# A change to a kernel

A Trainium2 kernel in Tile. Each change is traced through the code before it is run; then its result is given, and at the end why.

## The inputs

From the reference program:

~~~python
D_MODEL = 1024
BATCH = 1
SEQ = 512
DEPTH = 1
GRID_W = 64
NA_HEADS = 16
NA_HEAD_DIM = 64
ATTN_W = NA_HEADS * NA_HEAD_DIM
WIN_R = 8
WIN_C = 16
SSD_EXPAND = 2
D_INNER = SSD_EXPAND * D_MODEL
SSD_HEAD_DIM = 64
SSD_HEADS = D_INNER // SSD_HEAD_DIM
SSD_GROUPS = 8
HEADS_PER_GROUP = SSD_HEADS // SSD_GROUPS
D_STATE = 128
CONV_K = 5
CHUNK = 128
CONV_CH = D_INNER + 2 * SSD_GROUPS * D_STATE
NORM_GROUP = D_INNER // SSD_GROUPS
D_FF = 4 * D_MODEL
N_BRANCH = 2
N_IN = 3 * ATTN_W + D_INNER + CONV_CH + 2 * SSD_HEADS + N_BRANCH * D_MODEL
DN_ALPHA = (2 * DEPTH) ** 0.25
DN_BETA = (8 * DEPTH) ** -0.25
LN_EPS = 1e-5
RMS_EPS = 1e-5
kernel_name = "hybrid_natten_ssd_deepnorm_encoder"
~~~

The reference program's inputs, by name, type and shape:

~~~text
x: float32 [1, 512, 1024]
ln0_g: float32 [1024]
ln0_b: float32 [1024]
w_in: float32 [1, 1024, 11328]
conv_w: float32 [1, 5, 4096]
conv_b: float32 [1, 4096]
a_log: float32 [1, 2, 32]
dt_bias: float32 [1, 2, 32]
d_skip: float32 [1, 32]
ssd_norm_w: float32 [1, 2048]
rpb: float32 [1, 16, 15, 31]
w_attn_br: float32 [1, 1024, 1024]
w_ssd_br: float32 [1, 2048, 1024]
b_gate: float32 [1, 2048]
w_o: float32 [1, 1024, 1024]
ln1_g: float32 [1, 1024]
ln1_b: float32 [1, 1024]
w_ff1: float32 [1, 1024, 4096]
w_ff2: float32 [1, 4096, 1024]
ln2_g: float32 [1, 1024]
ln2_b: float32 [1, 1024]
~~~

## The kernel

This version passes the check below. Parts that the changes do not touch are left out, as marked.

~~~python
import heapq
import random
from contextlib import ExitStack
import numpy as np
import concourse.bass as bass
import concourse.tile as tile
from concourse import mybir
from concourse._compat import with_exitstack
F32 = mybir.dt.float32
F32R = mybir.dt.float32r
I32 = mybir.dt.int32
AF = mybir.ActivationFunctionType
ALU = mybir.AluOpType
PSUM = bass.MemoryType.PSUM
DRAM = bass.MemoryType.DRAM
P = 128
S = 512
D = 1024
NT = S // P
KD = D // P
D_INNER = 2048
D_FF = 4096
NH = 16
HD = 64
GW = 64
G = 8
HPG = 4
SH = 32
CT = 32
OFF_Q, OFF_K, OFF_V, OFF_Z = 0, 1024, 2048, 3072
OFF_X, OFF_B, OFF_C, OFF_DT, OFF_G = 5120, 7168, 8192, 9216, 9280
ALPHA = 2.0 ** 0.25
EPS = 1e-5
RPB_W = 48
BANKS = {"mm": 2, "tr": 2, "cb": 1, "yd": 1, "so": 2}
PC_CW = 0
PC_CB = PC_CW + CT * 5
PC_BG = PC_CB + CT
PC_NW = PC_BG + 16
# ... lines 40 to 43 left out
PC_N = PC_B1 + KD
CC_ID = 0
CC_TF = 128
CC_TB = 256
CC_MI = 384
CC_M0 = 640
CC_N = 896
NUDGES = ((265225, 0.01), (410045, 0.001), (566648, 0.0005), (745606, 0.0005), (658272, 0.001), (17203, 0.0005),
          (943025, 0.0005), (429358, 0.001), (235890, 0.0005), (366213, 0.001))
XN_ENG = (("DVE", "DVE"),) * 4
LN0_BANKS = (("tr", "tr", "yd", "so"), ("tr", "tr", "yd", "tr"))
WDT = ("DVE", 0.66)
W0_ENG = lambda nc: (nc.gpsimd, nc.vector, nc.gpsimd, nc.vector)
HMB_ENG = (("ACT", "DVE") * 4, ("DVE",) * KD)
class Plan:
    LAT = {"PE": 0.18, "DVE": 0.06, "ACT": 0.06, "POOL": 0.06, "SP": 0.0}
    TABLE = 1.28
    def __init__(self, tags):
        self.tags, self.ops, self.tiles = tags, [], {}
    class Tile:
        def __init__(self, plan, name, tag, make):
            self.name, self.tag, self.make, self.ap, self.users = name, tag, make, None, []
            plan.tiles[name] = self
        def __call__(self):
            if self.ap is None:
                self.ap = self.make()
            return self.ap
    def tile(self, name, tag, pool, shape, dtype):
        return Plan.Tile(self, name, tag, lambda: pool.tile(shape, dtype, tag=tag, bufs=self.tags[tag],
                                                            name=name))
    def have(self, name, tag, ap):
        t = Plan.Tile(self, name, tag, None)
        t.ap = ap
        return t
    def op(self, engine, us, fn, r=(), w=(), lock=False, table=None, filler=False, at=0.0):
        self.ops.append(dict(i=len(self.ops), e=engine, us=us, fn=fn, r=list(r), w=list(w), lock=lock,
                             table=table, filler=filler, at=at))
    def order(self, nudges=()):
# ... lines 82 to 101 left out
            o["tiles"] = sorted({k[0] for k in o["r"] + o["w"] if k[0] in self.tiles})
            for t in o["tiles"]:
# ... lines 104 to 139 left out
        left = {t: len(u) for t, u in users.items()}
        held = set()
# ... lines 142 to 150 left out
        ready_at = [o["at"] for o in ops]
        waiting = [i for i in range(n) if not deg[i]]
        ready = {e: [] for e in engines}
        for i in waiting:
# ... lines 155 to 170 left out
                for x in ops[i]["tiles"]:
# ... lines 172 to 185 left out
                    for x in o["tiles"]:
# ... lines 187 to 198 left out
                for x in o["tiles"]:
# ... lines 200 to 227 left out
        at = {i: p for p, i in enumerate(order)}
        pred = [set(p) for p in self.pred]
        slots = {g: [None] * c for g, c in self.tags.items()}
        for i in order:
            for x in ops[i]["tiles"]:
# ... lines 233 to 247 left out
        for _ in range(n):
# ... lines 249 to 275 left out
    def issue(self):
        for i in self.order(NUDGES):
            self.ops[i]["fn"]()
@with_exitstack
def encoder_layer(ctx, tc, x, w_in, w_attn_br, w_ssd_br, w_o, w_ff1, w_ff2, pcols, rows64,
                  d_skip, ln_rows, rpb_pad, consts, lmask, out, dbg=None):
    nc = tc.nc
    def dump(name, ap):
        if dbg is not None and name in dbg:
            nc.sync.dma_start(dbg[name], ap)
    cp = ctx.enter_context(tc.tile_pool(name="cp", bufs=1))
    wp = ctx.enter_context(tc.tile_pool(name="wp", bufs=2))
    dp = ctx.enter_context(tc.tile_pool(name="dp", bufs=1, space=DRAM))
    psx = ctx.enter_context(tc.tile_pool(name="psx", bufs=1, space=PSUM))
    def split_weights(parts, nk, ncol, name, hi, lo, eng=nc.vector, pool=None, after=None):
        st = (pool or wp).tile([P, nk, ncol], F32, tag="ws", name=f"ws_{name}")
        c = 0
        for src, r0, c0, n in parts:
            nc.sync.dma_start(
                st[:, :, c : c + n],
                src[r0 : r0 + nk * P, c0 : c0 + n].rearrange("(k p) c -> p k c", p=P),
            )
            c += n
        hk = nk // 2
        for i, k in enumerate((slice(0, hk), slice(hk, nk))):
            with tc.issue_after(after[i]) if after else ExitStack():
                nc.scalar.activation(hi[:, k], st[:, k], AF.Copy)
            (eng[i] if isinstance(eng, tuple) else eng).tensor_tensor(out=lo[:, k], in0=st[:, k], in1=hi[:, k].bitcast(F32),
                              op=ALU.subtract)
        return hi, lo
    def weights(parts, nk, ncol, name, eng=nc.vector, pool=None, after=None):
        hi = (pool or wp).tile([P, nk, ncol], F32R, tag="wh", name=f"wh_{name}")
        lo = (pool or wp).tile([P, nk, ncol], F32R, tag="wl", name=f"wl_{name}")
        return split_weights(parts, nk, ncol, name, hi, lo, eng, pool, after)
    def mm3(o, lh, ll, rh, rl, start, stop):
        nc.tensor.matmul(o, lh, rh, start=start, stop=False)
        nc.tensor.matmul(o, ll, rh, start=False, stop=False)
        nc.tensor.matmul(o, lh, rl, start=False, stop=stop)
    def rsqrt(pool, v, n, name, keep=None, eng=nc.vector):
        vh = pool.tile([P, n], F32, tag="rs_v", bufs=2, name=f"rs_v_{name}")
        eng.tensor_scalar(out=vh, in0=v, scalar1=EPS, scalar2=None, op0=ALU.add)
        vn = pool.tile([P, n], F32, tag="rs_n", bufs=2, name=f"rs_n_{name}")
        eng.tensor_scalar(out=vn, in0=vh, scalar1=-0.5, scalar2=None, op0=ALU.mult)
        y = pool.tile([P, n], F32, tag="rs_y", bufs=2, name=f"rs_y_{name}") if keep is None else keep
        eng.tensor_scalar(out=y.bitcast(I32), in0=vh.bitcast(I32), scalar1=-0.5,
                                scalar2=float(0x5F3759DF), op0=ALU.mult, op1=ALU.add)
        t = pool.tile([P, n], F32, tag="rs_t", bufs=2, name=f"rs_t_{name}")
        for _ in range(3):
# ... lines 324 to 336 left out
    def layer_norm_core(pool, src, dst, name, keep=None):
        st = pool.tile([P, 2, 6], F32, tag="ln_st", bufs=2, name=f"ln_st_{name}")
        for j in range(2):
            nc.vector.bn_stats(st[:, j, :], src[:, j * 512 : (j + 1) * 512])
        mv, y = keep or (pool.tile([P, 2], F32, tag="ln_mv", bufs=2, name=f"ln_mv_{name}"), None)
        nc.vector.bn_aggr(mv, st)
        r = rsqrt(pool, mv[:, 1:2], 1, name, y)
        nc.vector.tensor_scalar(out=dst, in0=src, scalar1=mv[:, 0:1], scalar2=r, op0=ALU.subtract,
                                op1=ALU.mult)
    hpool = tc.tile_pool(name="hT", bufs=1, reuse_waits="tile")
    xpool = hpool.__enter__()
    hTh = xpool.tile([P, KD, S], F32R, name="hTh")
    hTl = xpool.tile([P, KD, S], F32R, name="hTl")
    ysacc = xpool.tile([P, KD, S], F32, name="ysacc")
    gc = tc.tile_pool(name="gc", bufs=1, reuse_waits="tile")
    gcp = gc.__enter__()
    sb = tc.tile_pool(name="sb", bufs=1, reuse_waits="tile")
    sbp = sb.__enter__()
    ge = tc.tile_pool(name="ge", bufs=1, side="right", reuse_waits="tile")
    gep = ge.__enter__()
    cst = cp.tile([P, CC_N], F32, name="cst")
    pc = cp.tile([P, PC_N], F32, name="pc")
# ... lines 359 to 361 left out
    ones = gcp.tile([P, P], F32, name="ones")
    nc.vector.memset(ones, 1.0)
    eps = cp.tile([P, 1], F32, name="eps")
    nc.vector.memset(eps, EPS)
    warm = cp.tile([P, 1], F32, name="warm")
    nc.scalar.activation(warm, eps, AF.Sqrt)
    def to_channels(xn, t0, nt, gcol, bcol, dsth, dstl, pool, name):
        for k in range(KD):
            tp = psx.tile([P, nt, P], F32, tag="tr", bufs=BANKS["tr"], name=f"tp_{name}_{k}")
            for t in range(nt):
                nc.tensor.transpose(tp[:, t, :], xn[t][:, k * P : (k + 1) * P], ident)
            v = pool.tile([P, nt * P], F32, tag="tc_v", bufs=2, name=f"tc_{name}_{k}")
            nc.scalar.activation(v, tp, AF.Identity, bias=pc[:, bcol + k : bcol + k + 1],
                                 scale=pc[:, gcol + k : gcol + k + 1])
            sl = slice(t0 * P, (t0 + nt) * P)
            nc.vector.tensor_copy(dsth[:, k, sl], v)
            nc.vector.tensor_tensor(out=dstl[:, k, sl], in0=v, in1=dsth[:, k, sl].bitcast(F32),
                                    op=ALU.subtract)
    def project(ps, w, col, width=P):
        wh, wl = w
        for k in range(KD):
            mm3(ps, wh[:, k, col : col + width], wl[:, k, col : col + width], hTh[:, k, :],
                hTl[:, k, :], k == 0, k == KD - 1)
    def by_dir(t, c, g):
        return t[:, c, :].rearrange("p (d h) -> p d h", d=2)[:, :, g * HPG : (g + 1) * HPG]
# ... lines 387 to 391 left out
    def bank(name, tag, shape):
        return plan.tile(name, tag, psx, shape, F32)
    def local(name, tag, shape, dtype=F32):
        return plan.tile(name, tag, sbp, shape, dtype)
    def slab(name, parts, nk, ncol, engs):
        ws = plan.tile(f"ws_{name}", "ws", wp, [P, nk, ncol], F32)
        wh = plan.tile(f"wh_{name}", "wh", wp, [P, nk, ncol], F32R)
        wl = plan.tile(f"wl_{name}", "wl", wp, [P, nk, ncol], F32R)
        c = 0
        keys = []
        for j, (src, r0, c0, n) in enumerate(parts):
# ... lines 403 to 409 left out
        for i, (k, eng) in enumerate(zip((slice(0, hk), slice(hk, nk)), engs)):
# ... lines 411 to 416 left out
        return wh, wl
    def load(key, us, dst, source, at=0.0):
        op("SP", us, lambda: nc.sync.dma_start(dst() if callable(dst) else dst, source),
           r=() if key[0] in (xts[0].name, xts[1].name) else [("behind", 0)], w=[key], at=at)
    xts = [plan.tile(f"xt{t}", "bc", sbp, [P, D], F32) for t in range(NT)]
    xns = [plan.tile(f"xn{t}", "gt", gep, [P, D], F32) for t in range(NT)]
    def load_x(t):
        load((xts[t].name, 0), 1.5, xts[t], x[t * P : (t + 1) * P, :],
             4.6 if t > 1 else 0.0)
# ... lines 426 to 433 left out
    sts = [gcp.tile([P, 2, 6], F32, name=f"ln0_st{t}") for t in range(NT)]
    mv = cp.tile([P, NT, 2], F32, name="ln0_mv")
    rs = cp.tile([P, NT, 2], F32, name="ln0_rs")
    lv = gcp.tile([P, NT, 2], F32, name="ln0_v")
# ... lines 438 to 454 left out
        def newton(pr=pr, vh=vh, nv=nv, y=y):
            v_.reciprocal(y, vh)
            v_.tensor_tensor(out=vh, in0=y, in1=y, op=ALU.mult)
            v_.tensor_tensor(out=vh, in0=vh, in1=nv, op=ALU.mult)
            v_.scalar_tensor_tensor(out=y, in0=vh, scalar=1.5, in1=y, op0=ALU.add, op1=ALU.mult)
            v_.scalar_tensor_tensor(out=rs[:, pr, 1], in0=mv[:, pr, 0], scalar=-1.0, in1=y,
                                    op0=ALU.mult, op1=ALU.mult)
# ... lines 462 to 473 left out
    ws_dt = plan.tile("ws_dt", "cv", sbp, [P, KD, 64], F32)
    wh_dt = plan.tile("wh_dt", "cv", sbp, [P, KD, 64], F32R)
    wl_dt = plan.tile("wl_dt", "cv", sbp, [P, KD, 64], F32R)
# ... lines 477 to 484 left out
    nb0 = gcp.tile([P, KD], F32, name="nb0")
    op("DVE", 0.1, lambda: v_.tensor_scalar(out=nb0, in0=pc[:, PC_B0 : PC_B0 + KD], scalar1=-1.0,
                                            scalar2=None, op0=ALU.mult), r=[("pc", 0)], w=[("nb0", 0)])
    for half in range(2):
# ... lines 489 to 492 left out
                def f_tp(t=t, i=i, tpx=tpx, xn=xns[2 * half + t]):
                    for k in (2 * i, 2 * i + 1):
                        nc.tensor.transpose(tpx()[:, k % 2, t, :], xn()[:, k * P : (k + 1) * P], ident)
                op("PE", 0.25, f_tp, r=[(xns[2 * half + t].name, i // 2), ("ident", 0)],
                   w=[(tpx.name, t)])
        for k in range(KD):
# ... lines 499 to 504 left out
            hb_ = plan.tile(f"hmb{half}_{k}", "t1", sbp, [P, 2, 256], F32)
# ... lines 506 to 527 left out
    r64 = gcp.tile([P, 2, 64], F32, name="r64")
    load(("r64", 0), 0.2, r64, rows64.partition_broadcast(P), 5.0)
    msk = gcp.tile([P, HPG, P], I32, name="msk")
    load(("msk", 0), 0.8, msk, lmask, 5.0)
    dsk = gcp.tile([P, SH], F32, name="dsk")
    load(("dsk", 0), 0.1, dsk, d_skip.partition_broadcast(P), 5.0)
    dt = gcp.tile([P, NT, 64], F32, name="dt")
    amd = gcp.tile([P, NT, 64], F32, name="amd")
    eacs = gcp.tile([P, NT, 64], F32, name="eacs")
    dec = gcp.tile([P, NT, 64], F32, name="dec")
    wst = gcp.tile([P, NT, 64], F32, name="wst")
    ea = gcp.tile([P, 64], F32, name="ea")
    acs_d = dp.tile([G, NT, 2, HPG, P], F32, name="acs_d")
    dtT = plan.tile("dtT", "t2", sbp, [P, 2, 256], F32)
    acsT = plan.tile("acsT", "t2", sbp, [P, 2, 256], F32)
    tpd = bank("tp_dt", "tr", [P, NT, 64])
    scr = plan.tile("dts", "hst", sbp, [P, NT, 2, 256], F32)
    f2 = "p c h -> p (c h)"
    def s64(i):
        return scr().rearrange("p a b f -> p (a b) f")[:, i, :].rearrange("p (c h) -> p c h", c=NT)
    def flat(i):
        return scr().rearrange("p a b f -> p (a b) f")[:, i, :]
    XB, AB, RR, SS, PP, AD = range(6)
    def vop(us, f, r, w, lock=True):
        op("DVE", us, f, r=[(scr.name, q) if isinstance(q, int) else q for q in r],
           w=[(scr.name, q) if isinstance(q, int) else q for q in w], lock=lock)
    def aop(us, f, r, w, table=None):
        op("ACT", us, f, r=[(scr.name, q) if isinstance(q, int) else q for q in r],
           w=[(scr.name, q) if isinstance(q, int) else q for q in w], table=table)
    aop(0.6, lambda: a_.activation(dtT()[:64].rearrange("p a b -> p (a b)"), dtps()[:64], AF.Copy),
        [(dtps.name, 0), (dtps.name, 1)], [(dtT.name, 0)])
    def f_tpd():
        for c in range(NT):
            nc.tensor.transpose(tpd()[:, c, :], dtT()[:64, c // 2, (c % 2) * P : (c % 2 + 1) * P],
                                ident[:64, :64])
# ... lines 563 to 604 left out
    def f_pcs():
        nc.tensor.matmul(pcs()[:, 0, :, 0:32], tri_f, s64(AD)[:, :, 0:32], start=True, stop=True)
        nc.tensor.matmul(pcs()[:, 0, :, 32:64], tri_b, s64(AD)[:, :, 32:64], start=True, stop=True)
        nc.tensor.matmul(pcs()[:, 1], ones, s64(AD), start=True, stop=True)
# ... lines 609 to 611 left out
        def f_acsT(d=d, tri=tri, pt=pt):
            for c in range(NT):
                nc.tensor.matmul(pt()[:32, c * P : (c + 1) * P], s64(AD)[:, c, 32 * d : 32 * d + 32],
                                 tri, start=True, stop=True)
# ... lines 616 to 630 left out
    def project_ops(ps, w, col, half=None):
        wh, wl = w
        sl = slice(0, S) if half is None else slice(half * 256, (half + 1) * 256)
        hk = (0, 1) if half is None else (half,)
        for k in range(KD):
            op("PE", 0.69 if half is None else 0.37, lambda k=k: mm3(
                ps()[:, sl], wh()[:, k, col : col + P], wl()[:, k, col : col + P], hTh[:, k, sl],
                hTl[:, k, sl], k == 0, k == KD - 1),
               r=[(wh.name, k // 4), (wl.name, k // 4)] + [(n, k, q) for n in ("hTh", "hTl") for q in hk],
               w=[(ps.name, half or 0)], filler=True)
    def conv(g, i, ps, ct):
        acc = local(f"cv{g}_{i}", "cv", [P, S])
        def tap(j):
            return pc[:, PC_CW + ct * 5 + j : PC_CW + ct * 5 + j + 1]
# ... lines 645 to 672 left out
    def group_slabs(g):
        wb = slab(f"bc{g}", [(w_in, 0, OFF_B + g * P, P), (w_in, 0, OFF_C + g * P, P)], KD, 256,
                  (nc.gpsimd, nc.gpsimd) if g else W0_ENG(nc)[:2])
        wx = slab(f"x{g}", [(w_in, 0, OFF_X + g * 256, 256)], KD, 256,
                  (nc.gpsimd, nc.gpsimd) if g else W0_ENG(nc)[2:])
        return wb, wx
    def z_project(g):
        wh, wl = slab(f"z{g}", [(w_in, 0, OFF_Z + g * 256, 256)], KD, 256, (nc.gpsimd, nc.gpsimd))
# ... lines 681 to 686 left out
                    def mms(k=k, j=j, c=c, ps=ps):
                        for q in (k, k + 1):
                            mm3(ps()[:, j, :], hTh[:, q, c], hTl[:, q, c], wh()[:, q, :], wl()[:, q, :],
                                q == 0, q == KD - 1)
# ... lines 691 to 697 left out
    def of_pairs(t, g, a, step):
        v = t.rearrange("p c (d h) -> p (c d) h", d=2)[:, :, g * HPG : (g + 1) * HPG]
        return v[:, two(a, step)].unsqueeze(3).to_broadcast([P, 2, HPG, HD])
    def two(a, step):
        e = a + 2 * step
        return slice(a, e if e >= 0 else None, step)
    def heads(t):
        return t.rearrange("p d (h q) -> p d h q", h=HPG)
    def ssd(g, bT, cT, x0, x1):
# ... lines 707 to 710 left out
        def f_tpb():
            for c in range(NT):
                nc.tensor.transpose(tpb()[:, c, :], bT()[:, c * P : (c + 1) * P], ident)
# ... lines 714 to 716 left out
        cb = bank(f"cb{g}", "cb", [P, NT, P])
        def f_cb():
            for c in range(NT):
                sl = slice(c * P, (c + 1) * P)
                nc.tensor.matmul(cb()[:, c, :], bT()[:, sl], cT()[:, sl], start=True, stop=True)
# ... lines 722 to 725 left out
            def f_tpx(c2=c2, tpx=tpx):
                for j in range(2):
                    for i in range(2):
                        c = 2 * c2 + j
                        nc.tensor.transpose(tpx()[:, j, i * P : (i + 1) * P],
                                            xT[i]()[:, c * P : (c + 1) * P], ident)
# ... lines 732 to 743 left out
        def f_coef():
            nc.vector.tensor_tensor(out=coef(), in0=dt[:, :, 32 + g * HPG : 32 + (g + 1) * HPG],
                                    in1=cbd().unsqueeze(2).to_broadcast([P, NT, HPG]), op=ALU.mult)
            nc.vector.tensor_tensor(out=coef(), in0=coef(),
                                    in1=dsk[:, hs].unsqueeze(1).to_broadcast([P, NT, HPG]), op=ALU.add)
        op("DVE", 0.36, f_coef, r=[("dt", 0), ("dsk", 0)] + [(cbd.name, c) for c in range(NT)], w=[(coef.name, 0)], lock=True)
        hst = local(f"hst{g}", "hst", [P, NT, 2, 256])
        def hst8():
            return hst().rearrange("p c d f -> p (c d) f")
        def weighted(c, ds):
            xw = local(f"xw{g}_{c}", "xw", [P, 2, 256])
            def f(c=c, ds=ds):
                x4 = xtok()[:, c, :].rearrange("p (h q) -> p h q", h=HPG)
                if len(ds) == 2:
                    nc.gpsimd.tensor_tensor(
                        out=heads(xw()), in0=x4.unsqueeze(1).to_broadcast([P, 2, HPG, HD]),
                        in1=of_pairs(wst, g, 2 * c, 1), op=ALU.mult)
                else:
                    d = ds[0]
                    nc.gpsimd.tensor_tensor(
                        out=xw()[:, d, :].rearrange("p (h q) -> p h q", h=HPG), in0=x4,
                        in1=by_dir(wst, c, g)[:, d, :].unsqueeze(2).to_broadcast([P, HPG, HD]),
                        op=ALU.mult)
# ... lines 767 to 778 left out
        for step, (src, dst, si, di) in enumerate((((2, 3), (4, -1), (2, 5), (4, 3)),
                                                   ((4, -1), (6, -5), (4, 3), (6, 1)))):
# ... lines 781 to 794 left out
        for c2 in range(2):
            cs = slice(2 * c2, 2 * c2 + 2)
            yd = bank(f"yd{g}_{c2}", "yd", [P, 2, 256])
            for c in (2 * c2, 2 * c2 + 1):
# ... lines 799 to 811 left out
                op("DVE", 0.69, lambda c=c, bc=bc: nc.vector.tensor_tensor(
                    out=bc()[:, 1], in0=bc()[:, 1], in1=cb()[:, c : c + 1, :].to_broadcast([P, HPG, P]),
                    op=ALU.mult), r=[(bc.name, 1), (cb.name, 0)], w=[(bc.name, 1)])
                def f_yd(c=c, bc=bc, yd=yd):
                    for h in range(HPG):
                        nc.tensor.matmul(yd()[:, c % 2, h * HD : (h + 1) * HD], bc()[:, 1, h, :],
                                         xtok()[:, c, h * HD : (h + 1) * HD], start=True, stop=True)
# ... lines 819 to 833 left out
                def f_t1(c=c, d0=d0, d1=d1, ds=ds, yo=yo, t1=t1):
                    if len(ds) == 2:
                        ea4 = of_pairs(eacs, g, 2 * c, 1)
                    else:
                        ea4 = by_dir(eacs, c, g)[:, d0:d1, :].unsqueeze(3).to_broadcast(
                            [P, 1, HPG, HD])
                    nc.vector.tensor_tensor(out=heads(t1()[:, d0:d1]), in0=heads(yo()[:, d0:d1]),
                                            in1=ea4, op=ALU.mult)
# ... lines 842 to 864 left out
        def small(w, f, *r):
            op("POOL", 0.29, f, r=[(rt[n].name, 0) for n in r], w=[(rt[w].name, 0)], lock=True)
# ... lines 867 to 878 left out
        for _ in range(3):
# ... lines 880 to 895 left out
            def f_tpy(i=i, tpy=tpy):
                for c in range(NT):
                    nc.tensor.transpose(tpy()[:, c, :], yz()[:, c, i * P : (i + 1) * P], ident)
# ... lines 899 to 908 left out
        wh, wl = slab(f"sbr{g}", [(w_ssd_br, g * 256, 0, D)], 2, D, SBR_ENG)
# ... lines 910 to 924 left out
    def merge_gates(d2, br):
        wg = weights([(w_in, 0, OFF_G + br * D + d2 * 256, 256)], KD, 256, f"g{d2}_{br}")
        gt = gep.tile([P, 2, S], F32, tag="gt", bufs=4, name=f"gt{d2}_{br}")
        for j in range(2):
            d = 2 * d2 + j
            ps = psx.tile([P, S], F32, tag="mm", bufs=BANKS["mm"], name=f"ps_g{d}_{br}")
            project(ps, wg, j * P)
            nc.scalar.activation(gt[:, j, :], ps, AF.Sigmoid,
                                 bias=pc[:, PC_BG + br * KD + d : PC_BG + br * KD + d + 1])
        return gt
    def gate_ops(d2, br):
        wg = slab(f"g{d2}_{br}", [(w_in, 0, OFF_G + br * D + d2 * 256, 256)], KD, 256,
                  (nc.vector, nc.vector))
        gt = plan.tile(f"gt{d2}_{br}", "gt", gep, [P, 2, S], F32)
# ... lines 939 to 947 left out
    SBR_ENG = (nc.gpsimd, nc.gpsimd)
# ... lines 949 to 968 left out
    apool = tc.tile_pool(name="ap", bufs=1, reuse_waits="tile")
    app = apool.__enter__()
    aT = app.tile([P, KD, S], F32, tag="aT", name="aT")
    vpool = tc.tile_pool(name="vp", bufs=1, reuse_waits="tile")
    vpp = vpool.__enter__()
    vhl = vpp.tile([P, 4, NH // 2, 4, HD], F32R, name="vhl")
    hb = tc.tile_pool(name="hb", bufs=1, reuse_waits="tile")
    hbp = hb.__enter__()
    hBh = hbp.tile([P, KD, S], F32R, name="hBh")
    hBl = hbp.tile([P, KD, S], F32R, name="hBl")
    blk = "p (r b j) -> p b r j"
    for k in range(KD):
        for src, dst in ((hTh, hBh), (hTl, hBl)):
            nc.vector.tensor_copy(dst[:, k, :].rearrange("p (b r j) -> p b r j", r=8, b=4),
                                  src[:, k, :].bitcast(F32).rearrange(blk, r=8, b=4))
    for s in range(2):
        pss = [psx.tile([P, 512], F32, tag=tag, bufs=BANKS[tag], name=f"ps_v{s}_{b}")
               for b, tag in enumerate(("so", "tr", "so", "tr"))]
        for k0 in (0, 4):
# ... lines 988 to 1001 left out
    at = tc.tile_pool(name="at", bufs=1, reuse_waits="tile")
    atp = at.__enter__()
    klz = atp.tile([P, 2, S], F32R, name="klz")
    nc.gpsimd.memset(klz.bitcast(F32), 0.0)
    def q_views(src, dst):
        s3 = src.rearrange("p (r c) -> p r c", r=8)[:, ::-1, :]
        s4 = s3[:, :, 8:56].rearrange("p r (m i) -> p m r i", m=3)
        return ([(s4[:, m, :, ::-1], dst[:, m + 1]) for m in range(3)]
                + [(s3[:, :, 56:64][:, :, ::-1], dst[:, 0, :, 8:16]),
                   (s3[:, :, 0:8][:, :, ::-1], dst[:, 0, :, 0:8])])
    for pr in range(NH // 2):
        wqk = weights([(w_in, 0, OFF_Q + pr * P, P), (w_in, 0, OFF_K + pr * P, P)], KD, 256, f"qk{pr}")
        psq = psx.tile([P, S], F32, tag="mm", bufs=BANKS["mm"], name=f"ps_q{pr}")
        project(psq, wqk, 0)
        qf = atp.tile([P, S], F32, tag="qf", name=f"qf{pr}")
        nc.scalar.activation(qf, psq, AF.Copy, scale=0.125)
        qs = atp.tile([P, 2, 4, 8, 16], F32R, tag="qs", name=f"qs{pr}")
        halves = (slice(0, HD), slice(HD, P))
# ... lines 1020 to 1025 left out
        psk = psx.tile([P, S], F32, tag="mm", bufs=BANKS["mm"], name=f"ps_k{pr}")
        project(psk, wqk, P)
        kf = atp.tile([P, S], F32, tag="kf", name=f"kf{pr}")
        nc.scalar.activation(kf, psk, AF.Copy)
        kh = atp.tile([P, 2, S], F32R, tag="kh", name=f"kh{pr}")
# ... lines 1031 to 1035 left out
        for hh in range(2):
# ... lines 1037 to 1039 left out
            raw = atp.tile([P, 8, 32], F32, tag="raw", bufs=2, name=f"raw{h}")
# ... lines 1041 to 1045 left out
            bias = atp.tile([P, 2, 2, 8, 16], F32, tag="bias", name=f"bias{h}")
            for half in range(2):
                nc.gpsimd.tensor_tensor(
                    out=bias[:, 0, half], in0=raw[:, :, half * 16 : half * 16 + 16],
                    in1=cst[:, CC_MI + half * P : CC_MI + (half + 1) * P].rearrange(
                        "p (r j) -> p r j", r=8), op=ALU.add)
                nc.gpsimd.tensor_tensor(
                    out=bias[:, 1, half], in0=raw[:, :, (1 - half) * 16 : (1 - half) * 16 + 16],
                    in1=cst[:, CC_M0 + half * P : CC_M0 + (half + 1) * P].rearrange(
                        "p (r j) -> p r j", r=8), op=ALU.add)
            sc = atp.tile([P, 4, 256], F32, tag="sc", bufs=2, name=f"sc{h}")
            mx = atp.tile([P, 4], F32, tag="mx", bufs=2, name=f"mx{h}")
            sums = atp.tile([P, 4], F32, tag="sums", bufs=2, name=f"sums{h}")
            for m2 in range(2):
                pss = psx.tile([P, 2, 256], F32, tag="so", bufs=BANKS["so"], name=f"pss{h}_{m2}")
                for j in range(2):
                    m = 2 * m2 + j
                    bsl = slice(m - 1, m + 1) if m else slice(0, 4, 3)
                    nc.tensor.matmul(pss[:, j, :], qs[:, hh, m], kh_g[:, bsl], start=True, stop=False)
                    nc.tensor.matmul(pss[:, j, :], qs[:, hh, m], kl_g[:, bsl], start=False,
                                     stop=True)
                for j in range(2):
                    m = 2 * m2 + j
                    nc.vector.tensor_tensor_reduce(
                        out=sc[:, m, :], in0=pss[:, j, :],
                        in1=bias[:, 1 if m == 0 else 0].rearrange("p a r j -> p (a r j)"), scale=1.0,
                        scalar=-3.0e38, op0=ALU.add, op1=ALU.max, accum_out=mx[:, m : m + 1])
            nc.vector.tensor_scalar(out=mx, in0=mx, scalar1=-1.0, scalar2=None, op0=ALU.mult)
# ... lines 1074 to 1081 left out
            for b2 in range(2):
                tp = psx.tile([P, 2, 2, P], F32, tag="tr", bufs=BANKS["tr"], name=f"tp_p{h}_{b2}")
# ... lines 1084 to 1090 left out
                pth = atp.tile([P, 2, 2, P], F32R, tag="pth", bufs=3, name=f"pth{h}_{b2}")
                ptl = atp.tile([P, 2, 2, P], F32R, tag="ptl", bufs=3, name=f"ptl{h}_{b2}")
                nc.scalar.activation(pth, tp, AF.Copy)
                nc.vector.tensor_tensor(out=ptl, in0=tp, in1=pth.bitcast(F32), op=ALU.subtract)
                pts.append((pth, ptl))
            po = psx.tile([P, 4, P], F32, tag="yd", bufs=BANKS["yd"], name=f"po{h}")
            def pv(b, w0, nw, m0, start, stop):
                th, tl = (t[:, b % 2, w0 : w0 + nw, :] for t in pts[b // 2])
                v = vhl[:, b, pr, 2 * hh : 2 * hh + 2, :]
                nc.tensor.matmul(po[:, m0 : m0 + nw, :], v, th, start=start, stop=False)
                nc.tensor.matmul(po[:, m0 : m0 + nw, :], v, tl, start=False, stop=stop)
# ... lines 1102 to 1106 left out
            low = atp.tile([P, 4, P], F32, tag="low", name=f"low{h}")
            nc.scalar.activation(low[hp], po[HD - hh * HD : P - hh * HD], AF.Copy)
            pov, lov = (t[hp].rearrange("p m (r i) -> p m r i", r=8) for t in (po, low))
            for (dv, sv), (_, lv) in zip(q_views(aT[hp, pr, :], pov), q_views(aT[hp, pr, :], lov)):
# ... lines 1111 to 1115 left out
    agp = tc.tile_pool(name="ag", bufs=1, reuse_waits="tile")
    ag = agp.__enter__()
    aTh = ag.tile([P, KD, S], F32R, name="aTh")
    aTl = ag.tile([P, KD, S], F32R, name="aTl")
    for k in range(KD):
        ins = nc.scalar.activation(aTh[:, k], aT[:, k], AF.Copy)
        nc.vector.tensor_tensor(out=aTl[:, k], in0=aT[:, k], in1=aTh[:, k].bitcast(F32),
                                op=ALU.subtract)
    ya = app.tile([P, KD, S], F32, tag="aT", name="ya")
    for d2 in range(4):
        wa = weights([(w_attn_br, 0, d2 * 256, 256)], KD, 256, f"abr{d2}",
                     nc.vector if d2 else nc.gpsimd,
                     after=(ins.ins, ins.ins) if d2 == 1 else None)
        for j in range(2):
            d = 2 * d2 + j
            ps = psx.tile([P, S], F32, tag="mm", bufs=BANKS["mm"], name=f"ps_abr{d}")
            for k in range(KD):
                mm3(ps, wa[0][:, k, j * P : (j + 1) * P], wa[1][:, k, j * P : (j + 1) * P],
                    aTh[:, k, :], aTl[:, k, :], k == 0, k == KD - 1)
            nc.scalar.activation(ya[:, d, :], ps, AF.Copy)
    agp.__exit__(None, None, None)
    rx0 = tc.tile_pool(name="rx0", bufs=1, side="right", reuse_waits="tile")
    rx0p = rx0.__enter__()
    rows0 = rx0p.tile([P, 2, D], F32, name="rows0")
    def first_norm(t, xt, eng):
        nc.sync.dma_start(xt, x[t * P : (t + 1) * P, :])
        mean, rstd = ln0[t]
        eng.tensor_scalar(out=xt, in0=xt, scalar1=mean, scalar2=rstd, op0=ALU.subtract,
                                op1=ALU.mult)
        eng.tensor_tensor(out=xt, in0=xt, in1=rows0[:, 0, :], op=ALU.mult)
        eng.tensor_tensor(out=xt, in0=xt, in1=rows0[:, 1, :], op=ALU.add)
        return xt
    gp = tc.tile_pool(name="gp", bufs=1, side="right", reuse_waits="tile")
    gpp = gp.__enter__()
    mgh = gpp.tile([P, KD, S], F32R, name="mgh")
    mgl = gpp.tile([P, KD, S], F32R, name="mgl")
    for d2 in range(4):
# ... lines 1153 to 1155 left out
        for j in range(2):
            d = 2 * d2 + j
            g0, g1 = ga[:, j, :], gs[:, j, :]
            nc.gpsimd.tensor_tensor(out=g1, in0=g1, in1=ysacc[:, d, :], op=ALU.mult)
            nc.vector.tensor_tensor(out=g0, in0=ya[:, d, :], in1=g0, op=ALU.mult)
            nc.vector.tensor_tensor(out=g0, in0=g0, in1=g1, op=ALU.add)
            nc.scalar.activation(mgh[:, d, :], g0, AF.Copy)
            nc.vector.tensor_tensor(out=mgl[:, d, :], in0=g0, in1=mgh[:, d, :].bitcast(F32),
                                    op=ALU.subtract)
        if d2 == 0:
            for i in range(2):
                nc.sync.dma_start(rows0[:, i, :], ln_rows[i].partition_broadcast(P))
        if d2 == 2:
            h0 = {t: first_norm(t, rx0p.tile([P, D], F32, name=f"xr{t}"), nc.vector)
                  for t in range(2)}
    def row(i):
        r = gep.tile([P, D], F32, tag="gt", bufs=4, name=f"row{i}")
        nc.sync.dma_start(r, ln_rows[i].partition_broadcast(P))
        return r
    row1 = [row(2), row(3)]
# ... lines 1176 to 1178 left out
    fp = ctx.enter_context(tc.tile_pool(name="fp", bufs=1, reuse_waits="tile"))
    h1Th = fp.tile([P, KD, S], F32R, tag="h1Th", name="h1Th")
    h1Tl = fp.tile([P, KD, S], F32R, tag="h1Tl", name="h1Tl")
    acc = [fp.tile([P, D], F32, name=f"acc{t}") for t in range(NT)]
    h0.update({t: first_norm(t, acc[t], nc.gpsimd) for t in (2, 3)})
    w3p = ctx.enter_context(tc.tile_pool(name="w3", bufs=1, reuse_waits="tile"))
    ep = tc.tile_pool(name="ep", bufs=1, reuse_waits="tile")
    epp = ep.__enter__()
    wo_pool = tc.tile_pool(name="wo", bufs=1, reuse_waits="tile")
    wop = wo_pool.__enter__()
    def ff1_half(w1, j, ps, half):
        c = slice(half * 256, (half + 1) * 256)
        for k in range(KD):
            mm3(ps[:, c], w1[0][:, k, j * P : (j + 1) * P], w1[1][:, k, j * P : (j + 1) * P],
                h1Th[:, k, c], h1Tl[:, k, c], k == 0, k == KD - 1)
    def third(pool, name, shape=[P, KD, 256]):
        return [pool.tile(shape, F32R, tag=n, name=f"{n}_{name}") for n in ("wh3", "wl3")]
    wos = []
    for s in range(4):
        part = [(w_o, 0, s * 256, 256)]
        wos.append(weights(part, KD, 256, f"o{s}") if s < 2 else split_weights(
            part, KD, 256, f"o{s}", *third(wop if s == 2 else w3p, f"o{s}")))
    for t2 in range(2):
        toks = (2 * t2, 2 * t2 + 1)
        for s in range(4):
            cs = slice(s * 256, (s + 1) * 256)
            wo = wos[s]
            tag = ("mm", "so")[s % 2]
            pss = {t: psx.tile([P, 256], F32, tag=tag, bufs=BANKS[tag], name=f"ps_o{t}_{s}")
                   for t in toks}
            for k in range(KD):
                for t in toks:
                    ts_ = slice(t * P, (t + 1) * P)
                    mm3(pss[t], mgh[:, k, ts_], mgl[:, k, ts_], wo[0][:, k, :], wo[1][:, k, :],
                        k == 0, k == KD - 1)
# ... lines 1214 to 1216 left out
        if t2:
            early = []
            for s in range(2):
                w1 = weights([(w_ff1, 0, s * 256, 256)], KD, 256, f"f1_0_{s}")
                for j in range(2):
                    tag = ("so", "yd", "cb", "so")[2 * s + j]
                    ps = psx.tile([P, S], F32, tag=tag, bufs=BANKS[tag], name=f"ps_f1_0_{2 * s + j}")
                    ff1_half(w1, j, ps, 0)
# ... lines 1225 to 1232 left out
    ffp = ctx.enter_context(tc.tile_pool(name="ffp", bufs=1, reuse_waits="tile"))
    NQ = D_FF // D
    blocks = ffp.tile([P, 2, 2, 4, 256], F32R, tag="gl", bufs=1, name="blocks")
    pairs = [(blocks[:, i, 0], blocks[:, i, 1]) for i in range(2)]
    turn = [0]
    def ff2(ps, t, wh, wl, k0):
        ts_ = slice(t * P, (t + 1) * P)
        for k in range(4):
            mm3(ps, gh[:, k0 + k, ts_], gl[:, k0 + k, ts_], wh[:, k, :], wl[:, k, :],
                k0 + k == 0, k0 + k == KD - 1)
    def ff2_strassen(fq, r2):
        w = [ffp.tile([P, KD, 512], F32, tag="wr", bufs=2, name=f"w2r_{fq}_{n}") for n in range(2)]
        for n in range(2):
            for i in range(2):
                r0 = fq * D + i * 512
                nc.sync.dma_start(
                    w[n][:, 4 * i : 4 * i + 4, :],
                    w_ff2[r0 : r0 + 512, n * 512 : (n + 1) * 512].rearrange("(k p) c -> p k c", p=P))
        b = {(i, n): w[n][:, 4 * i : 4 * i + 4, :] for i in range(2) for n in range(2)}
        a = {(m, i): r2[:, 4 * i : 4 * i + 4, m * 256 : (m + 1) * 256] for m in range(2)
             for i in range(2)}
        halves = (slice(0, 2), slice(2, 4))
        def total(dst, x, y, op, eng):
            for d, k in zip(dst, halves):
                eng.tensor_tensor(out=d, in0=x[:, k], in1=y[:, k], op=op)
            return dst
        def split(hi, lo, src):
            for x, k in zip(src, halves):
                nc.scalar.activation(hi[:, k], x, AF.Copy)
                nc.vector.tensor_tensor(out=lo[:, k], in0=x, in1=hi[:, k].bitcast(F32),
                                        op=ALU.subtract)
            return hi, lo
        def cut(x):
            return [x[:, k] for k in halves]
        def left(name, x, y=None, op=ALU.add):
            hi, lo = pairs[turn[0] % len(pairs)]
            turn[0] += 1
            if y is None:
                return split(hi, lo, cut(x))
            t = ffp.tile([P, 4, 256], F32, tag="asum", bufs=1, name=f"as_{fq}_{name}")
            return split(hi, lo, total(cut(t), x, y, op, nc.vector))
        def right(name, x, y=None, op=ALU.add, dst=None):
            if y is None:
                x = cut(x)
            elif dst is not None:
                x = total(cut(dst), x, y, op, nc.gpsimd)
            else:
                x = total([gep.tile([P, 2, 512], F32, tag="gt", bufs=4, name=f"wt_{fq}_{name}_{i}")
                           for i in range(2)], x, y, op, nc.gpsimd)
            return split(wp.tile([P, 4, 512], F32R, tag="wh", name=f"wh_f2_{fq}_{name}"),
                         wp.tile([P, 4, 512], F32R, tag="wl", name=f"wl_f2_{fq}_{name}"), x)
        def banks(name, *tags):
            return [psx.tile([P, 512], F32, tag=t, bufs=BANKS[t], name=f"ps_f2_{fq}_{name}_{j}")
                    for j, t in enumerate(tags)]
        def product(pss, l, r):
            for k in range(4):
                for j, ps in enumerate(pss):
                    ts_ = slice(j * P, (j + 1) * P)
                    mm3(ps, l[0][:, k, ts_], l[1][:, k, ts_], r[0][:, k, :], r[1][:, k, :],
                        k == 0, k == 3)
        begun = set()
        def into(pss, m, n, op=ALU.add):
            cs = slice(n * 512, (n + 1) * 512)
            for j, ps in enumerate(pss):
                o = acc[2 * m + j][:, cs]
                if fq == 0 and (m, n) not in begun:
                    assert op is ALU.add
                    nc.vector.scalar_tensor_tensor(out=o, in0=o, scalar=ALPHA, in1=ps, op0=ALU.mult,
                                                   op1=ALU.add)
                else:
                    nc.vector.tensor_tensor(out=o, in0=o, in1=ps, op=op)
            begun.add((m, n))
        sub = ALU.subtract
        p3 = banks("3", "so", "so")
        product(p3, left("3", a[0, 0]), right("3", b[0, 1], b[1, 1], sub))
        into(p3, 0, 1)
        into(p3, 1, 1)
        p6 = banks("6", "yd", "cb")
        product(p6, left("6", a[1, 0], a[0, 0], sub), right("6", b[0, 1], b[0, 0], dst=b[0, 1]))
        into(p6, 1, 1)
        p4 = banks("4", "tr", "tr")
        product(p4, left("4", a[1, 1]), right("4", b[1, 0], b[0, 0], sub))
        into(p4, 0, 0)
        into(p4, 1, 0)
        p2 = banks("2", "so", "so")
        product(p2, left("2", a[1, 0], a[1, 1]), right("2", b[0, 0]))
        into(p2, 1, 0)
        into(p2, 1, 1, sub)
        r5 = right("5", b[1, 1])
        p1 = banks("1", "yd", "cb")
        product(p1, left("1", a[0, 0], a[1, 1]), right("1", b[0, 0], b[1, 1], dst=b[0, 0]))
        into(p1, 0, 0)
        into(p1, 1, 1)
        p5 = banks("5", "tr", "tr")
        product(p5, left("5", a[0, 0], a[0, 1]), r5)
        into(p5, 0, 1)
        into(p5, 0, 0, sub)
        p7 = banks("7", "so", "so")
        product(p7, left("7", a[0, 1], a[1, 1], sub), right("7", b[1, 0], b[1, 1], dst=b[1, 0]))
        into(p7, 0, 0)
    for fq in range(NQ):
        last = fq == NQ - 1
        if last:
            gh = ffp.tile([P, KD, S], F32R, tag="gh", bufs=1, name="gh3")
            gl = ffp.tile([P, KD, S], F32R, tag="gl", bufs=1, name="gl3")
        else:
            r2 = ffp.tile([P, KD, S], F32, tag="gh", bufs=1, name=f"r2_{fq}")
        for s in range(4):
            part = [(w_ff1, 0, fq * D + s * 256, 256)]
            if fq == 0 and s == 2:
                w1 = split_weights(part, KD, 256, "f1_0_2", *third(w3p, "f1_0_2"))
            elif fq or s > 1:
                w1 = weights(part, KD, 256, f"f1_{fq}_{s}")
            for j in range(2):
                f = 2 * s + j
                if fq == 0 and s < 2:
                    w1, ps = early[f]
                    ff1_half(w1, j, ps, 1)
                else:
                    ps = psx.tile([P, S], F32, tag="mm", bufs=BANKS["mm"], name=f"ps_f1_{fq}_{f}")
# ... lines 1353 to 1355 left out
                rl = ffp.tile([P, S], F32, tag="rl", bufs=2, name=f"rl{fq}_{f}")
                nc.scalar.activation(rl, ps, AF.Relu)
                if not last:
                    ins = nc.scalar.activation(r2[:, f, :], rl, AF.Square)
                else:
                    nc.vector.tensor_tensor(out=rl, in0=rl, in1=ps, op=ALU.mult)
                    nc.scalar.activation(gh[:, f, :], rl, AF.Copy)
                    nc.vector.tensor_tensor(out=gl[:, f, :], in0=rl, in1=gh[:, f, :].bitcast(F32),
                                            op=ALU.subtract)
                if fq == 0 and f == 4:
                    for t in range(NT):
                        for i, o in ((0, ALU.mult), (1, ALU.add)):
                            aff = nc.gpsimd.tensor_tensor(out=acc[t], in0=acc[t], in1=row1[i], op=o)
                            if t == 0 and i == 0:
                                tc.add_manual_dep(aff.ins, ins.ins.name, mybir.DependencyInfo(
                                    mybir.DependencyClass.Sync, mybir.DependencyReason.DATA),
                                    reason="behind the first channels")
        if not last:
            if fq == 0:
                third_pair = third(w3p, "blocks", [P, 2, 4, 256])
                pairs += [tuple(x[:, i] for x in third_pair) for i in range(2)]
            ff2_strassen(fq, r2)
    r0 = (NQ - 1) * D
    w2h = ffp.tile([P, KD, 512], F32R, tag="wr", bufs=2, name="w2h")
    w2l = ffp.tile([P, KD, 512], F32R, tag="wr", bufs=2, name="w2l")
    for k0 in (0, 4):
        split_weights([(w_ff2, r0 + k0 * P, 0, 512)], 4, 512, f"f2_3_0_{k0}",
                      w2h[:, k0 : k0 + 4], w2l[:, k0 : k0 + 4])
    slabs = [[(w2h[:, k0 : k0 + 4], w2l[:, k0 : k0 + 4]) for k0 in (0, 4)],
             [weights([(w_ff2, r0 + k0 * P, 512, 512)], 4, 512, f"f2_3_1_{k0}") for k0 in (0, 4)]]
    row2 = [row(4), row(5)]
    for t in range(NT):
        st = ffp.tile([P, 2, 6], F32, tag="ln2_st", bufs=2, name=f"ln2_st{t}")
        for i, slab in enumerate(slabs):
            ps = psx.tile([P, 512], F32, tag="mm", bufs=BANKS["mm"], name=f"ps_f2_3_{t}_{i}")
            for k0, w2 in zip((0, 4), slab):
                ff2(ps, t, *w2, k0)
            cs = slice(i * 512, (i + 1) * 512)
            nc.vector.tensor_tensor(out=acc[t][:, cs], in0=ps, in1=acc[t][:, cs], op=ALU.add)
            nc.vector.bn_stats(st[:, i, :], acc[t][:, cs])
        mv = ffp.tile([P, 2], F32, tag="ln2_mv", bufs=2, name=f"ln2_mv{t}")
        nc.vector.bn_aggr(mv, st)
        r = rsqrt(ffp, mv[:, 1:2], 1, f"2_{t}")
        for c in range(2):
            cs = slice(c * 512, (c + 1) * 512)
            nc.vector.scalar_tensor_tensor(out=acc[t][:, cs], in0=acc[t][:, cs], scalar=mv[:, 0:1],
                                           in1=row2[0][:, cs], op0=ALU.subtract, op1=ALU.mult)
            nc.vector.scalar_tensor_tensor(out=acc[t][:, cs], in0=acc[t][:, cs], scalar=r,
                                           in1=row2[1][:, cs], op0=ALU.mult, op1=ALU.add)
            nc.sync.dma_start(out[t * P : (t + 1) * P, cs], acc[t][:, cs])
    ge.__exit__(None, None, None)
def constants():
# ... lines 1408 to 1422 left out
def lay_out(inp):
    def cols(v, n):
        return v.reshape(n, P).T
# ... lines 1426 to 1432 left out
    arrays = {
        "x": a["x"][0], "w_in": a["w_in"][0], "w_attn_br": a["w_attn_br"][0],
        "w_ssd_br": a["w_ssd_br"][0], "w_o": a["w_o"][0], "w_ff1": a["w_ff1"][0],
        "w_ff2": a["w_ff2"][0], "pcols": pcols,
        "rows64": np.concatenate([a["dt_bias"].reshape(1, 64), a["a_log"].reshape(1, 64)]),
        "d_skip": a["d_skip"][0],
# ... lines 1439 to 1444 left out
def kernel(**inputs):
    import concourse.bacc as bacc
    from concourse.bass_utils import run_bass_kernel_spmd
    nc = bacc.Bacc("TRN2", target_bir_lowering=False, num_devices=1)
    arrays = {f"in_{k}": v for k, v in lay_out(inputs).items()}
    args = [nc.dram_tensor(k, v.shape, mybir.dt.from_np(v.dtype), kind="ExternalInput").ap()
            for k, v in arrays.items()]
    args.append(nc.dram_tensor("out_0", (S, D), F32, kind="ExternalOutput").ap())
    with tile.TileContext(nc, schedule_with_timeline_sim=True) as tc:
        encoder_layer(tc, *args)
    r = run_bass_kernel_spmd(nc, [arrays], core_ids=[0])
    return r.results[0]["out_0"].reshape(1, S, D)
~~~

## The check

Each version is built for the chip and then run in the instruction-level simulator with its race detector on. The run must end, and the outputs must be finite and agree with the reference within bounds. A version can fail by a data race, a semaphore race, a deadlock, NaN or inf, wrong values, a read of memory that it has not written, or a refusal by the build. The simulator fills memory that was never written with NaN and refuses most reads of bytes that still belong to an earlier tile. Tile gives a tile its slot at its first write; tiles of one tag take their slots in the order in which the code first writes them, while other ready work may be reordered; a deadlock over slots is found when the kernel is built. The race detector takes semaphore waits and drains, with what follows from them, as order. Queue order serves between TensorE's matmuls and transposes, except in the row-tile case below; on another engine it does not order a compute instruction's write after an earlier compute instruction's read, whatever the distance. It also counts as data races, when nothing orders them, two engines on one PSUM bank and 32-partition quadrant, reads included; two matmuls from different row tiles of one tiling mode into one bank and quadrant; and two Pool instructions in which different Q7 cores both read or both write the same 16 partitions, the cores being counted from each operand's start partition. A wait on an engine's compute instruction covers its earlier compute instructions. Most reads of SBUF or PSUM bytes last written under another tensor's name are refused, padding included.

## Change 1, to the kernel above

~~~diff
--- before.py
+++ after.py
@@ -1241,20 +1241,23 @@
             mm3(ps, gh[:, k0 + k, ts_], gl[:, k0 + k, ts_], wh[:, k, :], wl[:, k, :],
                 k0 + k == 0, k0 + k == KD - 1)
     def ff2_strassen(fq, r2):
-        w = [ffp.tile([P, KD, 512], F32, tag="wr", bufs=2, name=f"w2r_{fq}_{n}") for n in range(2)]
-        for n in range(2):
-            for i in range(2):
-                r0 = fq * D + i * 512
-                nc.sync.dma_start(
-                    w[n][:, 4 * i : 4 * i + 4, :],
-                    w_ff2[r0 : r0 + 512, n * 512 : (n + 1) * 512].rearrange("(k p) c -> p k c", p=P))
-        b = {(i, n): w[n][:, 4 * i : 4 * i + 4, :] for i in range(2) for n in range(2)}
+        def rows(i, n, h=slice(0, 4)):
+            r0 = fq * D + i * 512
+            return w_ff2[r0 : r0 + 512, n * 512 : (n + 1) * 512].rearrange(
+                "(k p) c -> p k c", p=P)[:, h]
+        def block(i, n):
+            t = ffp.tile([P, 4, 512], F32, tag="wr", bufs=4, name=f"w2r_{fq}_{i}{n}")
+            nc.sync.dma_start(t, rows(i, n))
+            return t
+        def plus(t, i, n):
+            nc.gpsimd.dma_start(t, rows(i, n), accum_op=ALU.add)
+            return t
         a = {(m, i): r2[:, 4 * i : 4 * i + 4, m * 256 : (m + 1) * 256] for m in range(2)
              for i in range(2)}
         halves = (slice(0, 2), slice(2, 4))
-        def total(dst, x, y, op, eng):
+        def total(dst, x, y, op):
             for d, k in zip(dst, halves):
-                eng.tensor_tensor(out=d, in0=x[:, k], in1=y[:, k], op=op)
+                nc.vector.tensor_tensor(out=d, in0=x[:, k], in1=y[:, k], op=op)
             return dst
         def split(hi, lo, src):
             for x, k in zip(src, halves):
@@ -1270,17 +1273,11 @@
             if y is None:
                 return split(hi, lo, cut(x))
             t = ffp.tile([P, 4, 256], F32, tag="asum", bufs=1, name=f"as_{fq}_{name}")
-            return split(hi, lo, total(cut(t), x, y, op, nc.vector))
-        def right(name, x, y=None, op=ALU.add, dst=None):
-            if y is None:
-                x = cut(x)
-            elif dst is not None:
-                x = total(cut(dst), x, y, op, nc.gpsimd)
-            else:
-                x = total([gep.tile([P, 2, 512], F32, tag="gt", bufs=4, name=f"wt_{fq}_{name}_{i}")
-                           for i in range(2)], x, y, op, nc.gpsimd)
+            return split(hi, lo, total(cut(t), x, y, op))
+        def right(name, x):
             return split(wp.tile([P, 4, 512], F32R, tag="wh", name=f"wh_f2_{fq}_{name}"),
-                         wp.tile([P, 4, 512], F32R, tag="wl", name=f"wl_f2_{fq}_{name}"), x)
+                         wp.tile([P, 4, 512], F32R, tag="wl", name=f"wl_f2_{fq}_{name}"),
+                         x if isinstance(x, list) else cut(x))
         def banks(name, *tags):
             return [psx.tile([P, 512], F32, tag=t, bufs=BANKS[t], name=f"ps_f2_{fq}_{name}_{j}")
                     for j, t in enumerate(tags)]
@@ -1303,32 +1300,40 @@
                     nc.vector.tensor_tensor(out=o, in0=o, in1=ps, op=op)
             begun.add((m, n))
         sub = ALU.subtract
+        b01, b10, b11, b00 = block(0, 1), block(1, 0), block(1, 1), block(0, 0)
+        plus(b01, 1, 1)
+        plus(b10, 0, 0)
+        neg = [gep.tile([P, 2, 512], F32, tag="gt", bufs=4, name=f"neg_{fq}_{i}") for i in range(2)]
+        for i, k in enumerate(halves):
+            nc.scalar.activation(neg[i], b11[:, k], AF.Copy, scale=-1.0)
+            nc.gpsimd.dma_start(neg[i], rows(0, 0, k), accum_op=ALU.add)
         p3 = banks("3", "so", "so")
-        product(p3, left("3", a[0, 0]), right("3", b[0, 1], b[1, 1], sub))
+        product(p3, left("3", a[0, 0]), right("3", b01))
         into(p3, 0, 1)
         into(p3, 1, 1)
-        p6 = banks("6", "yd", "cb")
-        product(p6, left("6", a[1, 0], a[0, 0], sub), right("6", b[0, 1], b[0, 0], dst=b[0, 1]))
-        into(p6, 1, 1)
-        p4 = banks("4", "tr", "tr")
-        product(p4, left("4", a[1, 1]), right("4", b[1, 0], b[0, 0], sub))
+        p4 = banks("4", "yd", "cb")
+        product(p4, left("4", a[1, 1]), right("4", b10))
         into(p4, 0, 0)
         into(p4, 1, 0)
-        p2 = banks("2", "so", "so")
-        product(p2, left("2", a[1, 0], a[1, 1]), right("2", b[0, 0]))
+        p2 = banks("2", "tr", "tr")
+        product(p2, left("2", a[1, 0], a[1, 1], sub), right("2", b00))
+        plus(b00, 0, 1)
         into(p2, 1, 0)
         into(p2, 1, 1, sub)
-        r5 = right("5", b[1, 1])
+        p5 = banks("5", "so", "so")
+        product(p5, left("5", a[0, 0], a[0, 1], sub), right("5", b11))
+        plus(b11, 1, 0)
+        into(p5, 0, 0)
+        into(p5, 0, 1, sub)
         p1 = banks("1", "yd", "cb")
-        product(p1, left("1", a[0, 0], a[1, 1]), right("1", b[0, 0], b[1, 1], dst=b[0, 0]))
+        product(p1, left("1", a[0, 0], a[1, 1], sub), right("1", neg))
         into(p1, 0, 0)
         into(p1, 1, 1)
-        p5 = banks("5", "tr", "tr")
-        product(p5, left("5", a[0, 0], a[0, 1]), r5)
-        into(p5, 0, 1)
-        into(p5, 0, 0, sub)
+        p6 = banks("6", "tr", "tr")
+        product(p6, left("6", a[1, 0], a[0, 0], sub), right("6", b00))
+        into(p6, 1, 1)
         p7 = banks("7", "so", "so")
-        product(p7, left("7", a[0, 1], a[1, 1], sub), right("7", b[1, 0], b[1, 1], dst=b[1, 0]))
+        product(p7, left("7", a[0, 1], a[1, 1], sub), right("7", b11))
         into(p7, 0, 0)
     for fq in range(NQ):
         last = fq == NQ - 1
@@ -1372,16 +1377,13 @@
                                     reason="behind the first channels")
         if not last:
             if fq == 0:
-                third_pair = third(w3p, "blocks", [P, 2, 4, 256])
-                pairs += [tuple(x[:, i] for x in third_pair) for i in range(2)]
+                more = third(w3p, "blocks", [P, 2, 4, 256])
+                pairs += [tuple(x[:, i] for x in more) for i in range(2)]
             ff2_strassen(fq, r2)
     r0 = (NQ - 1) * D
-    w2h = ffp.tile([P, KD, 512], F32R, tag="wr", bufs=2, name="w2h")
-    w2l = ffp.tile([P, KD, 512], F32R, tag="wr", bufs=2, name="w2l")
-    for k0 in (0, 4):
-        split_weights([(w_ff2, r0 + k0 * P, 0, 512)], 4, 512, f"f2_3_0_{k0}",
-                      w2h[:, k0 : k0 + 4], w2l[:, k0 : k0 + 4])
-    slabs = [[(w2h[:, k0 : k0 + 4], w2l[:, k0 : k0 + 4]) for k0 in (0, 4)],
+    slabs = [[split_weights([(w_ff2, r0 + k0 * P, 0, 512)], 4, 512, f"f2_3_0_{k0}", *[
+                  ffp.tile([P, 4, 512], F32R, tag="wr", bufs=4, name=f"w2{n}_{k0}") for n in "hl"])
+              for k0 in (0, 4)],
              [weights([(w_ff2, r0 + k0 * P, 512, 512)], 4, 512, f"f2_3_1_{k0}") for k0 in (0, 4)]]
     row2 = [row(4), row(5)]
     for t in range(NT):
~~~

### Trace

1. The hunks, in order.
 - `ff2_strassen` head: two `wr` tiles `[P, KD, 512]` with `bufs=2` become four tiles `[P, 4, 512]` with `bufs=4`. `rows`, `block` and `plus` are new; `plus` is a Pool-queue DMA with `accum_op=ALU.add`. `total` loses its engine argument.
 - `left`, `right`: `left` calls the shorter `total`. `right` only splits a tile or a list, and the `gt` tiles `wt_*` go.
 - Product list: new order 3, 4, 2, 5, 1, 6, 7, with new signs, new bank tags and two `gt` tiles `neg_*`.
 - Main loop and tail: `third_pair` becomes `more`; `w2h`/`w2l` become four `wr` tiles of half the size.

2. Algebra. Is the product still a·b? Write C[m,n] for what `into` adds to.
 - p3 = a00(b01+b11) goes to C01 and C11. p4 = a11(b10+b00) goes to C00 and C10.
 - p2 = (a10−a11)b00 goes to +C10 and −C11. p5 = (a00−a01)b11 goes to +C00 and −C01.
 - p1 = (a00−a11)(b00−b11) goes to C00 and C11. p6 = (a10−a00)(b00+b01) goes to C11. p7 = (a01−a11)(b11+b10) goes to C00.
 - C01 = a00b01 + a00b11 − a00b11 + a01b11 = a00b01 + a01b11.
 - C10 = a11b10 + a11b00 + a10b00 − a11b00 = a10b00 + a11b10.
 - C00 = a11b10 + a11b00 + a00b11 − a01b11 + a00b00 − a00b11 − a11b00 + a11b11 + a01b11 + a01b10 − a11b11 − a11b10 = a00b00 + a01b10.
 - C11 = a00b01 + a00b11 − a10b00 + a11b00 + a00b00 − a00b11 − a11b00 + a11b11 + a10b00 + a10b01 − a00b00 − a00b01 = a11b11 + a10b01.
 All four sums are right, provided each right operand holds the named value when it is split.

3. Contents of the four blocks over one call.
 - b01: load of rows(0,1), then `plus(b01, 1, 1)`, then the split for p3. Value b01+b11.
 - b10: load, then `plus(b10, 0, 0)`, then the split for p4. Value b10+b00.
 - b00: load, split for p2 (`right("2", b00)`), then `plus(b00, 0, 1)`, then the split for p6. Value b00, then b00+b01, since `rows` reads DRAM and not the altered b01 tile.
 - b11: load, two ACT reads into `neg`, split for p5, then `plus(b11, 1, 0)`, then the split for p7. Value b11, then b11+b10.
 - `neg[i]`: `nc.scalar.activation(neg[i], b11[:, k], AF.Copy, scale=-1.0)` gives −b11; then rows(0, 0, k) is added, giving b00−b11.
 In Python, `right("2", ...)` is evaluated inside `product(...)`, before the `plus(b00, 0, 1)` line, so the trace order matches the values. The same holds for `right("5", b11)`.

4. Ordering of the accumulating DMAs. Could `plus(b01, 1, 1)` read b01 before the SP load lands? The Trainium skill's DMA page warns that an accumulate reads its destination and writes it later, and that DMAs on a queue are not ordered without the completion semaphore. The load is on SP and the accumulate on Pool, both writing the tile b01. That is a write after a write on a tracked tile, so a wait on the load's semaphore precedes the issue. The split's ACT and DVE reads follow as reads after that write. For `plus(b00, 0, 1)` the earlier readers are the ACT copies and the DVE subtractions of p2's split; the write waits on both. For `plus(b11, 1, 0)` they are the `neg` activations and p5's split. For `neg[i]` the preceding write is ACT's. Each pair touches one tracked tile, and no two accumulates on one tile are adjacent without an ordered access between them. Closed by tile tracking, with no manual semaphore in these lines.

5. Legality of the accumulate. The destination is SBUF F32 and the source DRAM F32, so there is no cast. The queue is `nc.gpsimd`, and the skill's DMA page ties accumulate to the GpSimd software path. The destination names each element once: `[P, 4, 512]`, or `[P, 2, 512]` for `neg`. Runs are 512 floats, 2 KiB; 128·4 = 512 runs per DMA, or 32 per engine over 16 engines, small for the ring. The partition dim is dim 0 on the SBUF side. Whether the builder spells the keyword `accum_op` is not shown by the code; nothing contradicts it.

6. Shapes. `rows(i, n, h)` rearranges 512 rows to `[P, 4, 512]` and slices k. For `neg[1]`, `k = slice(2, 4)`, giving `[P, 2, 512]`, equal to the tile. `right("1", neg)` passes the list through; `split` zips it with `halves`, so `hi[:, 0:2]` takes `neg[0]` and `hi[:, 2:4]` takes `neg[1]`. A tile is not a list, so `cut` applies elsewhere. `halves` is defined before any call that uses it. `total` has one caller left, `left`, with the four-argument form. No other use of `w`, `b` or `third_pair` is printed.

7. First touches of `acc` at fq = 0. `begun` is empty: p3 meets (0,1) and (1,1) with add, p4 meets (0,0) and (1,0) with add. All four are scaled by ALPHA once, and `assert op is ALU.add` holds. The first subtraction, p2 into (1,1), comes after. p5 into (0,1) with sub likewise follows p3.

8. Slots of `wr`. Each tile is 4·512·4 = 8192 bytes; four give 32768. Before it was two of 16384. No growth. In a call, loads run b01, b10, b11, b00. At fq = 1 they take slots as fq = 0's tiles end: b01 after p3's split, b10 after p4's, b00 after p6's, b11 after p7's. All these are earlier code. SP's waiting loads cannot hold up something those ends need: the w1 slabs of fq = 1 stand before them in code, and p3..p7 of fq = 0 need no later SP load. At the tail the writes run w2h_0, w2l_0, w2h_4, w2l_4, replacing fq = 2's four blocks. Could w2l_0 be needed while all four are held? They end without any tail instruction, so no cycle.

9. Slots of `gt`. Four slots; `row1` holds two until the `aff` operations at f = 4 of fq = 0. `neg_0_0` and `neg_0_1` fit in the other two in any case. Then fq = 1's pair and fq = 2's pair take turns, and `row2` takes two at the end. The `neg` tiles live from their ACT write to p1's split, which depends on earlier products and their wh/wl slots. Pool issues `plus` b01, b10, `neg` 0, `neg` 1, then `plus` b00, which waits for p2's split. That split needs a wh slot, freed by p3's matmuls, which need only `plus(b01)`. No cycle.

10. `wh`/`wl` and PSUM. The first writes go 3, 4, 2, 5, 1, 6, 7, two slots per tag, each freed by the product two earlier. Banks: p3 so/so, p4 yd/cb, p2 tr/tr, p5 so/so, p1 yd/cb, p6 tr/tr, p7 so/so. Each `[P, 512]` F32 is one 2 KiB bank. p5 must wait for p3's two `into` reads of `so`, which precede it. At fq = 0 the `early` banks so, yd, cb, so end with the relu work of f = 0..3. In `product`, start is at k = 0 and stop at k = 3, one group per bank, so no clearing of another group's bits.

11. `left`. `asum` has one slot, with five sums per call: 2, 5, 1, 6, 7. `pairs` turns seven times per call over four pairs, created at fq = 0 before the call. The views are into tracked tiles, so a rewrite waits for the matmul reads. p3 and p4 take a00 and a11 directly, as their formulas need.

12. Tail. `split_weights(..., 4, 512, name, hi, lo)` gets two `[P, 4, 512]` F32R tiles per k0 and returns `(hi, lo)`. `ff2(ps, t, *w2, k0)` indexes `wh[:, k, :]` for k = 0..3 with gh at k0 + k. Both halves are written by ACT and DVE before reading, and the names w2h_0, w2l_0, w2h_4, w2l_4 are distinct.

13. Precision. Accumulation is F32 and replaces F32 adds. The sums of r2 blocks become differences of non-negative numbers, so operands do not grow. The split into hi and lo is unchanged.

14. Weighing. No fault was found in algebra, slots, banks or order. The riskiest access is `plus(b00, 0, 1)`, an in-place accumulate between two splits of one tile; it is closed by the read-then-write and write-then-read waits on that tile. The remaining risk is how the builder and simulator treat an accumulating DMA. The forecast is that the version passes.

Verdict before the run: it passes the check (chance of passing: 86 in 100).

### Result

The version passed the check.

## Why change 1 passed

A near version deadlocked:

~~~text
DeadlockException: Deadlock detected!
Tile ws_f1_1_2_9102 (needed by I-9103, InstDMACopy from kernel.py::294) is waiting for a slot of tag 'ws' of pool 'wp' (bufs=2); all of that tag's slots are held by ws_f1_1_0_8974, ws_f1_1_1_9038.
Tile w2r_1_11_9232 (needed by I-9233, InstDMACopy from kernel.py::1250) is waiting for a slot of tag 'wr' of pool 'ffp' (bufs=4); all of that tag's slots are held by w2r_0_00_8668, w2r_0_11_8666, w2r_1_01_9228, w2r_1_10_9230.
Tile wh3_blocks_8660 (needed by I-8807, InstActivation from kernel.py::1264) is waiting for a slot of tag 'wh3' of pool 'w3' (bufs=1); all of that tag's slots are held by wh3_blocks_8658.
[cut]
~~~

From that version to this one:

~~~diff
--- before.py
+++ after.py
@@ -1378,6 +1378,6 @@
         if not last:
             if fq == 0:
-                pairs += [tuple(x[:, i] for x in third(w3p, "blocks", [P, 2, 4, 256]))
-                          for i in range(2)]
+                more = third(w3p, "blocks", [P, 2, 4, 256])
+                pairs += [tuple(x[:, i] for x in more) for i in range(2)]
             ff2_strassen(fq, r2)
     r0 = (NQ - 1) * D
~~~

The easiest place to break was the one-slot tag `wh3` in `w3p`. `third` uses the pool's `bufs=1`, and `pairs` keeps its tiles for the rest of the block products. The passing line `more = third(w3p, "blocks", [P, 2, 4, 256])` calls `third` once; both extra pairs are the views `x[:, i]` of one `wh3` and one `wl3` tile.

In the near version the call sits inside the comprehension and runs for each `i`. Two `wh3` tiles result: `wh3_blocks_8658` backs `pairs[2]` and `wh3_blocks_8660` backs `pairs[3]`. `left` picks `pairs[turn[0] % len(pairs)]`. At `fq` 0, turn 2 (p2) writes the first and turn 3 (p5) the second. The first is used again at turns 6, 10, 14 and 18, so its slot is not free at turn 3, while those turns come after it. The message shows this: `wh3_blocks_8660`, needed by I-8807, waits for the slot held by `wh3_blocks_8658`.

The `wr` and `ws` lines are likely consequences: with p5 stopped, `w2r_0_11` and `w2r_0_00` keep their slots. The rule, tiles of one tag share `bufs` slots and a slot is held until its tile's last use, is Tile's; the code gives the count. The version before change 1 had the same single call, as `third_pair`.

On a chip. No chip run of this version is shown, and a pass in the simulator leaves that open.

The trace in hindsight. The forecast was right. Steps 3, 4 and 8 to 10 decided it: operand contents, tracked in-place accumulates, slots and banks. The trace never counted `wh3`/`wl3` slots, the risk that the near version met; step 1 only noted the renaming.

Step 11, "over four pairs, created at fq = 0 before the call", is false: two come from `blocks` before the loop, and two are added at `fq` 0. Step 5, "128·4 = 512 runs per DMA", is false for `neg`: its DMAs have 128·2 = 256 runs, 16 per engine.

Step 5 left the spelling `accum_op` open; the pass settles that the builder and simulator take it, and no more. Step 10's remark on the `early` banks rests partly on left-out lines, since the lines that fill `early` are not printed.

To carry over. When a change rewrites where long-lived tiles of a `bufs=1` tag are made, count how often the allocating call runs, comprehensions included, and check whether an earlier tile is used again after a later one's first write.
